# A change to a kernel

A Trainium2 kernel in raw Bass. Each change is traced through the code before it is run; then its result is given, and at the end why.

## The inputs

From the reference program:

~~~python
D_MODEL = 1024
BATCH = 1
SEQ = 512
DEPTH = 2
CHUNK = 64
D_PLE = 256
N_GROUPS = 4
GROUP_W = D_MODEL // N_GROUPS
HEAD_DIM = 64
N_HEADS_GROUP = GROUP_W // HEAD_DIM
D_FF = 2816
NORM_EPS = 1e-6
CONV_W = 4
LRU_C = 8.0
FOX_BLOCK = 128
RW_DECAY_RANK = 64
RW_A_RANK = 64
RW_GATE_RANK = 128
RW_IN_W = 3 * GROUP_W + RW_DECAY_RANK + RW_A_RANK + RW_GATE_RANK
RW_OFFSETS = (GROUP_W, 2 * GROUP_W, 3 * GROUP_W, 3 * GROUP_W + RW_DECAY_RANK,
              3 * GROUP_W + RW_DECAY_RANK + RW_A_RANK)
RW_GN_EPS = 64e-5
SW_WINDOW = 128
SW_WINDOW_CHUNKS = SW_WINDOW // CHUNK
SW_KV_HEADS = 2
KV_W = SW_KV_HEADS * HEAD_DIM
IN_WIDTHS = (GROUP_W, GROUP_W,
             GROUP_W, GROUP_W, GROUP_W, N_HEADS_GROUP,
             GROUP_W, GROUP_W, GROUP_W,
             RW_DECAY_RANK, RW_A_RANK, RW_GATE_RANK,
             GROUP_W, KV_W, KV_W)
D_IN = sum(IN_WIDTHS)
IN_OFFSETS = tuple(int(o) for o in np.cumsum(IN_WIDTHS)[:-1])
~~~

The reference program's inputs, by name, type and shape:

~~~text
x: float32 [1, 512, 1024]
p: float32 [2, 1, 512, 256]
ffn1_pre: float32 [2, 1024]
ffn1_post: float32 [2, 1024]
ffn1_wg: float32 [2, 1024, 2816]
ffn1_wu: float32 [2, 1024, 2816]
ffn1_wd: float32 [2, 2816, 1024]
mix_pre: float32 [2, 1024]
mix_post: float32 [2, 1024]
w_in: float32 [2, 1024, 2820]
lru_conv_w: float32 [2, 4, 256]
lru_conv_b: float32 [2, 256]
lru_wa: float32 [2, 4, 64, 64]
lru_ba: float32 [2, 256]
lru_wx: float32 [2, 4, 64, 64]
lru_bx: float32 [2, 256]
lru_lambda: float32 [2, 256]
fox_fb: float32 [2, 4]
rw_mu: float32 [2, 1024]
rw_w0: float32 [2, 256]
rw_w2: float32 [2, 64, 256]
rw_a0: float32 [2, 256]
rw_a2: float32 [2, 64, 256]
rw_g2: float32 [2, 128, 256]
rw_kk: float32 [2, 256]
rw_ka: float32 [2, 256]
rw_rk: float32 [2, 4, 64]
rw_ln_g: float32 [2, 256]
rw_ln_b: float32 [2, 256]
sw_sinks: float32 [2, 4]
grp_gain: float32 [2, 1024]
w_out: float32 [2, 1024, 1024]
ffn2_pre: float32 [2, 1024]
ffn2_post: float32 [2, 1024]
ffn2_wg: float32 [2, 1024, 2816]
ffn2_wu: float32 [2, 1024, 2816]
ffn2_wd: float32 [2, 2816, 1024]
pe_pre: float32 [2, 1024]
pe_wg: float32 [2, 1024, 1024]
pe_wp: float32 [2, 256, 1024]
pe_post: float32 [2, 1024]
~~~

## The kernel

This version passes the check below. Parts that the changes do not touch are left out, as marked.

~~~python
from contextlib import ExitStack
import numpy as np
import concourse.bass as bass
from concourse import mybir
F32 = mybir.dt.float32
F32R = mybir.dt.float32r
ALU = mybir.AluOpType
ACT = mybir.ActivationFunctionType
AX = mybir.AxisListType
P = 128
SEQ = 512
TB = SEQ // P
D = 1024
KD = D // P
DFF = 2816
KF = DFF // P
DEPTH = 2
GW = 256
NH = 4
HD = 64
DPLE = 256
UNIT = 2048
UP_STEPS = KF // 2
DOWN = KF // 2
FFN_UNITS = 2 * UP_STEPS + DOWN
# ... lines 26 to 37 left out
CH = 64
NCH = SEQ // CH
# ... lines 40 to 53 left out
CST = {}
_at = 0
for _n, _w in (("ident", 128), ("ones", 128), ("bones", 128), ("causal", 128), ("band", 256), ("tri", 128),
# ... lines 57 to 59 left out
NCST = _at
NCST_F32 = CST["mask4"]
# ... lines 62 to 66 left out
Y_BASE = {N_FFN1P: 0, N_MIXP: 8, N_FFN2P: 16, N_PEP: 24}
LAYER_SEMS = ["small_in", "raw0", "raw1", "hi_done", "lo_done", "unit_done", "sq_ready", "stat_mm", "ysq_rdy", "ysq_sum", "stat_post", "norm_sd",
        "norm_r", "norm_rstd", "rstd_used", "h_f", "h_hi_rdy", "h_rdy", "x_upd", "x_pool", "y_scaled", "sq_pair", "silu_done",
        "act_f", "act_hi_rdy", "act_rdy", "down_d", "y_evac", "dve_step", "act_step", "tile_evac",
        "wf_rdy", "f_mm", "f_t", "f_tr", "f_y", "f_ln", "f_lf", "c_mm", "c_rdy", "cb_mm", "cb_rdy",
        "lam_e", "lam_sp", "lru_xc", "lru_mm", "lru_gt", "lru_a", "lru_t", "lru_s", "lru_poly", "lru_th",
        "lru_y", "at_s", "at_sc", "at_max", "at_es", "at_exp", "at_p", "at_tr", "at_pt", "at_pv",
        "at_y", "z_mixed", "rw_tanh", "rw_lora", "rw_gates", "rw_cum", "rw_E", "rw_kkr", "rw_sqk", "rw_ss",
        "rw_nrm", "rw_ops", "rw_bonus", "rw_tr", "rw_tok", "rw_bon", "rw_A", "rw_am", "rw_xl", "rw_P",
        "rw_Pe", "rw_TP", "rw_updw", "rw_updt", "rw_av", "rw_avE", "rw_m1", "rw_m1E", "rw_vp", "rw_vpE", "rw_u",
        "rw_usb", "rw_x", "rw_s", "rw_y", "rw_yE", "rw_mean", "rw_ym", "rw_ysq", "rw_var", "rw_sd", "rw_kn", "rw_knb", "rw_gs", "rw_gsb",
        "rw_done", "p_in", "p_hi", "p_rdy", "pt_mm", "gate_rdy", "grp_sq", "grp_sum", "grp_mm", "grp_sd", "grp_r",
        "grp_rstd"]
ATT_UNITS = 2 * NH * TB
ATT_TICKS = 3 + ATT_UNITS + 4
R_PREP = 4
DENSE = ["R"] * 7
# ... lines 84 to 90 stand in the diff
class Buffers:
    pass
class Semaphores:
    pass
def make_semaphores(make):
    s = Semaphores()
    s.in_cst, s.in_masks, s.out_dma = make("in_cst"), make("in_masks"), make("out_dma")
    s.in_x = [make(f"in_x{n}") for n in range(KD // 2)]
    s.of_layer = [make(name) for name in LAYER_SEMS]
    (s.small_in, s.raw0, s.raw1, s.hi_done, s.lo_done, s.unit_done, s.sq_ready,
     s.stat_mm, s.ysq_rdy, s.ysq_sum, s.stat_post, s.norm_sd, s.norm_r, s.norm_rstd, s.rstd_used, s.h_f,
     s.h_hi_rdy, s.h_rdy, s.x_upd, s.x_pool, s.y_scaled, s.sq_pair, s.silu_done, s.act_f, s.act_hi_rdy, s.act_rdy,
     s.down_d, s.y_evac, s.dve_step, s.act_step, s.tile_evac, s.wf_rdy, s.f_mm, s.f_t, s.f_tr,
     s.f_y, s.f_ln, s.f_lf, s.c_mm, s.c_rdy, s.cb_mm,
     s.cb_rdy, s.lam_e, s.lam_sp, s.lru_xc, s.lru_mm, s.lru_gt, s.lru_a,
     s.lru_t, s.lru_s, s.lru_poly, s.lru_th, s.lru_y, s.at_s,
     s.at_sc, s.at_max, s.at_es, s.at_exp, s.at_p, s.at_tr, s.at_pt, s.at_pv,
# ... lines 108 to 111 left out
     s.rw_vpE, s.rw_u, s.rw_usb, s.rw_x, s.rw_s, s.rw_y, s.rw_yE, s.rw_mean,
# ... lines 113 to 115 left out
     s.grp_rstd) = s.of_layer
    return s
def host_constants():
    c = np.zeros((P, NCST), np.float32)
    i = np.arange(P)
    c[:, CST["ident"]:CST["ident"] + P] = np.eye(P)
    c[:, CST["ones"]:CST["ones"] + P] = 1
    same = (i[:, None] // CH) == (i[None, :] // CH)
# ... lines 124 to 134 left out
    first = (i[:, None] // CH) * CH + CH
    c[:, CST["band"]:CST["band"] + 2 * P] = np.where((w[None] >= first) & (w[None] < first + P), 0, NEG)
    c[:, CST["tri"]:CST["tri"] + P] = i[:, None] <= i[None, :]
    c[:, CST["reset"]:CST["reset"] + SEQ] = (np.arange(SEQ) % CH != 0)[None]
    c[:, CST["cols"]:CST["cols"] + 4] = np.array([EPS, GN_EPS, 1.0, 0.0], np.float32)[None]
    return c
def build(nc, x_in, p_in, units, small, consts, out):
    ctx = ExitStack()
    with ctx:
        def sb(name, shape, dt=F32):
            return ctx.enter_context(nc.sbuf_tensor(name, shape, dt))
        x = sb("x", [P, KD, SEQ])
        raw = sb("raw", [P, 2, UNIT])
        whi = sb("whi", [P, 2, UNIT], F32R)
        wlo = sb("wlo", [P, 2, UNIT], F32R)
        scr = sb("scr", [P, 4, SEQ])
        sm = sb("sm", [P, NSMALL])
        cst = sb("cst", [P, NCST_F32])
        masks = sb("masks", [P, NCST - NCST_F32], mybir.dt.bfloat16)
        sd = sb("sd", [P, 4 * TB])
# ... lines 155 to 161 stand in the diff
            return nc.alloc_sbuf_tensor_at(name, [P] + shape, dt, offset=base + 4 * tile_offset)
        HALF, TOP = 16 * SEQ, 38 * SEQ + 16
        h_hi, h_lo = at("h_hi", 0, [KD, SEQ], F32R), at("h_lo", 8 * SEQ, [KD, SEQ], F32R)
        y_ffn = at("y_ffn", 0, [KD, SEQ])
        act_hi = at("act_hi_t", HALF, [KF, SEQ], F32R)
        act_lo = at("act_lo_t", HALF + KF * SEQ, [KF, SEQ], F32R)
        y_mix, gate = at("y_mix", HALF, [KD, SEQ]), at("gate", HALF + 8 * SEQ, [KD, SEQ])
        ysq = [at("ysq_ffn", HALF, [KD, SEQ]), at("ysq", HALF + 16 * SEQ, [KD, SEQ])]
        p_raw = at("p_raw", 8 * SEQ, [2, SEQ])
        p_hi, p_lo = at("p_hi", 10 * SEQ, [2, SEQ], F32R), at("p_lo", 12 * SEQ, [2, SEQ], F32R)
        o = HALF
        z = at("z", o, [8, SEQ + 1]); o += 8 * (SEQ + 1)
        lg = at("lg", o, [2, SEQ]); o += 1024
        fq = at("fq", o, [2, SEQ]); o += 1024
        fk = at("fk", o, [2, SEQ]); o += 1024
        fv = at("fv", o, [TB, GW]); o += 1024
        sq = at("sq", o, [2, SEQ]); o += 1024
        sk = at("sk", o, [SEQ]); o += 512
        sv = at("sv", o, [TB, 2 * HD]); o += 512
        lx = at("lx", o, [2, SEQ + 3]); o += 2 * (SEQ + 3)
        assert o <= TOP
        def rt(name, tile, shape=None):
            return at(name, TOP + tile * SEQ, shape or [SEQ])
        kr = rt("kr", 0, [2, SEQ])
        e1, e3, e2, bg, kg, nrm, bon, gg = (rt(n, 2 + i) for i, n in enumerate(
            ("e1", "e3", "e2", "bg", "kg", "nrm", "bon", "gg")))
        tok = rt("tok", 10, [4, TB, P])
        st = rt("st", 0, [NCH, HD])
        m1, av, us, yr, vp = rt("m1", 3), rt("av", 4, [8, HD]), rt("us", 5, [8, HD]), rt("yr", 6), rt("vp", 7, [8, HD])
        gsd, ym = rt("gsd", 4), rt("ym", 7)
        am = at("am", 0, [8, 4, P])
        tm, wm, xl, pm = (at(n, 4096 + 1024 * i, [8, P]) for i, n in enumerate(("tm", "wm", "xl", "pm")))
        xc, gr, gi, la, lth = (rt(n, 14 + i) for i, n in enumerate(("xc", "gr", "gi", "la", "lth")))
        cb, prob, probT = rt("cb", 14, [2, SEQ]), rt("prob", 16, [3, SEQ]), rt("probT", 19, [2, SEQ])
        gsq = rt("gsq", 14, [6, SEQ])
        psum = ctx.enter_context(nc.psum_tensor("psum", [P, 8, SEQ], F32))
        s = make_semaphores(lambda name: ctx.enter_context(nc.semaphore(name)))
        b = Buffers()
        b.s, b.x, b.raw, b.whi, b.wlo, b.scr = s, x, raw, whi, wlo, scr
        b.psum, b.sm, b.cst, b.masks, b.sd = psum, sm, cst, masks, sd
        b.rinv, b.wf_hi, b.wf_lo, b.tiny, b.h_hi, b.h_lo = rinv, wf_hi, wf_lo, tiny, h_hi, h_lo
        b.y_ffn, b.act_hi, b.act_lo, b.y_mix, b.gate, b.p_raw = y_ffn, act_hi, act_lo, y_mix, gate, p_raw
        b.p_hi, b.p_lo, b.z, b.lx, b.lg, b.fq = p_hi, p_lo, z, lx, lg, fq
        b.fk, b.fv, b.sq, b.sk, b.sv, b.kr = fk, fv, sq, sk, sv, kr
        b.e1, b.e3, b.e2, b.bg, b.kg, b.nrm = e1, e3, e2, bg, kg, nrm
        b.bon, b.gg, b.tok, b.st, b.m1, b.av = bon, gg, tok, st, m1, av
        b.us, b.yr, b.vp, b.gsd, b.ym, b.am = us, yr, vp, gsd, ym, am
# ... lines 209 to 218 stand in the diff
    s, scr = b.s, b.scr
# ... lines 220 to 230 stand in the diff
            nc.vector.tensor_copy(b.masks[:, :], scr[:, :, :].rearrange("p a n -> p (a n)")[:, 0:NCST - NCST_F32])
def store_output(nc, out, b):
    s = b.s
    with nc.Block() as block:
        @block.sync
        def _(sp):
            for n in range(KD // 2):
                sp.dma_start(out[:, 2 * n:2 * n + 2, :], b.x[:, 2 * n:2 * n + 2, :]).then_inc(s.out_dma, 16)
            sp.wait_ge(s.out_dma, 16 * (KD // 2))
def run_layer(nc, layer, p_in, units, small, b):
    s, x, raw, whi, wlo, scr, psum = b.s, b.x, b.raw, b.whi, b.wlo, b.scr, b.psum
    h_hi, h_lo, y_ffn, y_mix, gate, act_hi, act_lo = b.h_hi, b.h_lo, b.y_ffn, b.y_mix, b.gate, b.act_hi, b.act_lo
    z, lx, lg, fq, fk, fv, sq, sk, sv = b.z, b.lx, b.lg, b.fq, b.fk, b.fv, b.sq, b.sk, b.sv
    sm, cst, sd, rinv, tiny = b.sm, b.cst, b.sd, b.rinv, b.tiny
    V, A, T = nc.vector, nc.scalar, nc.tensor
    def vec(name, j=0, w=1):
        return sm[:, VEC[name] + j:VEC[name] + j + w]
    def mat(name, a, w):
        return sm[:, SM[name] + a:SM[name] + a + w]
    def con(name, a=0, w=P):
        if CST[name] >= NCST_F32:
            return b.masks[:, CST[name] - NCST_F32 + a:CST[name] - NCST_F32 + a + w]
        return cst[:, CST[name] + a:CST[name] + a + w]
    ident, ones, bones = con("ident"), con("ones"), con("bones")
    eps, gn_eps, one = con("cols", 0, 1), con("cols", 1, 1), con("cols", 2, 1)
    YG = [lambda j: lx[:, j, 3:3 + SEQ], lambda j: fq[:, j, :], lambda j: z[:, 4 + j, 1:1 + SEQ], lambda j: fk[:, j, :]]
    SPLIT_ORDER = [0, 1, 2, 3, 6, 7, 4, 5]
# ... lines 258 to 264 stand in the diff
    rinv_a = tiny[:, 128:160]
    knorm, gnorm = tiny[:, 160:168], tiny[:, 168:176]
    def ubase(stage):
        return {0: U_FFN1, 1: U_FFN2}[stage]
    def sp_program(sp):
        sp.dma_start(sm[:, :], small[bass.ds(layer, 1)].rearrange("a p n -> (a p) n")).then_inc(s.small_in, 16)
        lu = units[bass.ds(layer, 1)].rearrange("a u p n -> (a u) p n")
        for j in range(2):
            sp.dma_start(raw[:, j, :], lu[j]).then_inc(s.raw0 if j == 0 else s.raw1, 16)
        with sp.Fori(0, NUNITS // 2 - 1) as i:
            for j in range(2):
                src = units[bass.ds(layer, 1), bass.ds(2 * i + (2 + j), 1)].rearrange("a u p n -> (a u p) n")
                sp.wait_ge(s.lo_done, 2 * i + (j + 1))
                sp.dma_start(raw[:, j, :], src).then_inc(s.raw0 if j == 0 else s.raw1, 16)
    def pool_program(pool):
        def lo(j, u):
            pool.wait_ge(s.hi_done, u + 1)
# ... lines 282 to 291 left out
        def help_norm(n, y):
            q = PRE[n]
            def add_pair(i):
                pool.wait_ge(s.sq_ready, KD * q + 2 * i + 2)
                a = 2 * (i % 2)
                nc.gpsimd.tensor_tensor(scr[:, a, :], scr[:, a, :], scr[:, a + 1, :], ALU.add).then_inc(s.sq_pair, 1)
# ... lines 298 to 312 left out
    def spread(bank, column):
        for t in range(TB):
            last = T.matmul(psum[:, bank, t * P:(t + 1) * P], column(t), ident, start=True, stop=True)
        return last
    def spread_heads(bank, values):
        for hh in range(2):
            for t in range(TB):
                last = T.matmul(psum[hh * HD:(hh + 1) * HD, bank, t * P:(t + 1) * P],
                                values[:, 2 * t + hh:2 * t + hh + 1].broadcast_to([P, HD]), ident, start=True, stop=True)
        return last
    def head_sums(bank, src):
        for t in range(TB):
            last = T.matmul(psum[:, bank, 2 * t:2 * t + 2], src[:, t * P:(t + 1) * P], bones[:, 0:P:HD],
                            start=True, stop=True)
        return last
    def pe_attention(pe):
        pe.wait_ge(s.f_t, 1)
        for t in range(TB):
            last = T.transpose(psum[:, 2, t * NH:(t + 1) * NH], b.probT[0:NH, 0, t * P:(t + 1) * P], ident[0:NH, 0:NH])
        last.then_inc(s.f_tr, 1)
# ... lines 333 to 341 stand in the diff
        for h in range(NH):
            spread(h, lambda t: ctok[:, t * NH + h:t * NH + h + 1].broadcast_to([P, P])).then_inc(s.cb_mm, 1)
        yield
        def scores(n):
            kind, h, i = n // 16, (n // 4) % 4, n % 4
            if n >= 2:
                pe.wait_ge(s.at_sc, n - 1)
            else:
                pe.wait_ge(s.cb_rdy, n + 1)
            q = slice(i * P, (i + 1) * P)
            if kind == 0:
                r = slice(HD * (h % 2), HD * (h % 2) + HD)
                w = (i + 1) * P
                T.matmul(psum[:, n % 2, 0:w], fq[r, h // 2, q], fk[r, h // 2, 0:w], start=True, stop=False)
                last = T.matmul(psum[:, n % 2, w - P:w], ident, con("causal"), start=False, stop=True)
            else:
                r = slice(HD * (h // 2), HD * (h // 2) + HD)
# ... lines 359 to 362 left out
        def key_blocks(n):
            kind, i = n // 16, n % 4
            return list(range(0, i + 1)) if kind == 0 else list(range(max(i - 1, 0), i + 1))
# ... lines 366 to 374 left out
        def weigh(n):
# ... lines 376 to 382 left out
            rows = slice(HD * (h % 2), HD * (h % 2) + HD)
            blocks = key_blocks(n)
            for j, kb in enumerate(blocks):
                v = fv[:, kb, h * HD:(h + 1) * HD] if kind == 0 else sv[:, kb, (h // 2) * HD:(h // 2) * HD + HD]
# ... lines 387 to 398 left out
    def pe_rwkv(pe):
        for p in range(2):
# ... lines 401 to 411 left out
            head_sums(7, scr[:, 0, :]).then_inc(s.rw_ss, 1)
# ... lines 413 to 416 left out
            T.matmul(psum[:, 6, :], bones, scr[:, 1, :], start=True, stop=True).then_inc(s.rw_bonus, 1)
# ... lines 418 to 420 left out
            for q, src in ((0, b.kr[:, 0, :]), (1, b.bg[:, :]), (3, z[:, 6 + p, 1:1 + SEQ]), (2, b.kg[:, :])):
                if q == 2:
                    pe.wait_ge(s.rw_bon, p + 1)
                for t in range(TB):
# ... lines 425 to 431 left out
            for q in range(8):
                hh, t = q % 2, q // 2
                r = slice(HD * hh, HD * hh + HD)
                if q >= 4:
                    pe.wait_ge(s.rw_am, 8 * p + q - 3)
                kk_r = b.kr[r, :, t * P:(t + 1) * P]
# ... lines 438 to 469 left out
            pe.wait_ge(s.rw_updw, 12 * (p + 1))
            for q in range(8):
                hh, t = q % 2, q // 2
                last = T.matmul(psum[:, 4, q * HD:(q + 1) * HD], b.am[:, q, 2, :], b.tok[:, 3, t, hh * HD:(hh + 1) * HD],
                                start=True, stop=True)
            last.then_inc(s.rw_av, 1)
            for q in range(8):
                hh, t = q % 2, q // 2
                last = T.matmul(psum[hh * HD:(hh + 1) * HD, 5, t * P:(t + 1) * P],
                                b.tok[:, 0, t, hh * HD:(hh + 1) * HD], b.wm[:, q, :], start=True, stop=True)
            last.then_inc(s.rw_m1, 1)
            yield
            pe.wait_ge(s.rw_avE, p + 1)
            for q in range(8):
                last = T.matmul(psum[:, 6, q * HD:(q + 1) * HD], b.wm[:, q, :], b.av[:, q, :], start=True, stop=True)
            last.then_inc(s.rw_vp, 1)
# ... lines 486 to 491 stand in the diff
                for hh in range(2):
                    hr = slice(hh * HD, (hh + 1) * HD)
                    last = T.matmul(psum[r, 4 + 2 * hh, 0:HD], b.m1[hr, cc * CH:(cc + 1) * CH], b.st[hr, cc, :],
                                    start=True, stop=True)
                last.then_inc(s.rw_u, 1)
                yield
                if cc < NCH - 1:
                    pe.wait_ge(s.rw_usb, 8 * p + cc + 1)
                    for hh in range(2):
                        hr = slice(hh * HD, (hh + 1) * HD)
# ... lines 502 to 520 stand in the diff
            yield
            pe.wait_ge(s.rw_ysq, p + 1)
            head_sums(5, scr[:, 0, :]).then_inc(s.rw_var, 1)
            pe.wait_ge(s.rw_gs, p + 1)
            spread_heads(4, gnorm).then_inc(s.rw_gsb, 1)
            yield
    def group_sum(bank, col, i):
        for t in range(TB):
            last = T.matmul(psum[:, bank, col + t:col + t + 1], b.gsq[:, i % 6, t * P:(t + 1) * P], ones[:, 0:1],
                            start=(i in (0, 6) and t == 0), stop=(i in (4, 7) and t == TB - 1), skip_group_check=True)
        if i in (4, 7):
            last.then_inc(s.grp_mm, 1)
    def last_rstd(pe):
        pe.wait_ge(s.grp_r, 2)
        spread(6, lambda t: rinv[:, 12 + t:13 + t].broadcast_to([P, P])).then_inc(s.grp_rstd, 1)
    def pe_groups(pe):
        pe.wait_ge(s.at_y, 4)
# ... lines 538 to 547 left out
    def pe_program(pe):
        def blk(slot, n):
            return whi[:, slot, n * P:(n + 1) * P], wlo[:, slot, n * P:(n + 1) * P]
        def mm3(dst, w, a_hi, a_lo, start, stop):
            T.matmul(dst, w[0], a_hi, start=start, stop=False)
            T.matmul(dst, w[0], a_lo, start=False, stop=False)
            return T.matmul(dst, w[1], a_hi, start=False, stop=stop)
        def mm3t(dst, a_hi, a_lo, w_hi, w_lo, start, stop):
            T.matmul(dst, a_hi, w_hi, start=start, stop=False)
            T.matmul(dst, a_hi, w_lo, start=False, stop=False)
            return T.matmul(dst, a_lo, w_hi, start=False, stop=stop)
        def stat(n, i, bank):
# ... lines 560 to 565 left out
            for t in range(TB):
                last = T.matmul(psum[:, bank, t:t + 1], scr[:, (0, 2, 0, 2, 3)[i], t * P:(t + 1) * P], ones[:, 0:1],
                                start=(i == 0 and t == 0), stop=(i == SUMS - 1 and t == TB - 1),
                                skip_group_check=True)
            last.then_inc(s.stat_mm, 1)
        def stat_post(n, bank):
# ... lines 572 to 574 left out
            for i, k in enumerate((0, KD - 2, KD - 1)):
# ... lines 576 to 579 left out
                for t in range(TB):
                    last = T.matmul(psum[:, bank, t:t + 1], sqs[:, k, t * P:(t + 1) * P], ones[:, 0:1],
                                    start=(i == 0 and t == 0), stop=(i == 2 and t == TB - 1), skip_group_check=True)
# ... lines 583 to 603 left out
        def ffn(f):
# ... lines 605 to 612 left out
                                   k == 0, k == KD - 1)
                last.then_inc(s.unit_done, 1)
            def up_unit():
                for k in range(KD):
                    for j in range(2):
                        last = mm3(psum[:, 2 + j, :], blk((u0 + 1) % 2, 2 * k + j), h_hi[:, k, :], h_lo[:, k, :],
                                   k == 0, k == KD - 1)
                last.then_inc(s.unit_done, 1)
            pe.wait_ge(s.lo_done, u0 + 1)
            gate_unit(True)
            pe.wait_ge(s.lo_done, u0 + 2)
            up_unit()
            with pe.Fori(0, UP_STEPS - 1) as i:
                pe.wait_ge(s.lo_done, 2 * i + (u0 + 3))
                pe.wait_ge(s.silu_done, i + (UP_STEPS * f + 2))
                gate_unit(False)
                pe.wait_ge(s.lo_done, 2 * i + (u0 + 4))
# ... lines 630 to 640 stand in the diff
            def act_tile(t, m, ff):
                if isinstance(m, int):
                    return t[:, 2 * m + ff, :]
                return t[:, bass.ds(2 * m + ff, 1), :].rearrange("p a n -> p (a n)")
            pe.wait_ge(s.lo_done, d0 + 1)
            pe.wait_ge(s.act_rdy, UP_STEPS * f + 2)
            down(d0 % 2, 0, True)
            with pe.Fori(0, 4) as i:
                for j in (1, 2):
                    pe.wait_ge(s.lo_done, 2 * i + (d0 + j + 1))
                    pe.wait_ge(s.act_rdy, 2 * i + (UP_STEPS * f + j + 2))
                    down((d0 + j) % 2, 2 * i + j, False)
            pe.wait_ge(s.lo_done, d0 + 10)
            pe.wait_ge(s.act_rdy, UP_STEPS * f + 11)
            down((d0 + 9) % 2, 9, False)
            pe.wait_ge(s.lo_done, d0 + 11)
            pe.wait_ge(s.act_rdy, UP_STEPS * (f + 1) + 1)
            slot = (d0 + 10) % 2
            for d in range(KD):
                for ff in range(2):
                    last = mm3(psum[:, d, :], blk(slot, ff * KD + d), act_hi[:, 20 + ff, :], act_lo[:, 20 + ff, :],
                               False, ff == 1)
                last.then_inc(s.down_d, 1)
                if d == KD - 1:
                    pe.wait_ge(s.down_d, KD * (f + 1))
                    pe.sem_inc(s.unit_done, 1)
            pe.wait_ge(s.y_evac, Y_BASE[n_post] + 1)
            stat_post(n_post, 0)
            pe.wait_ge(s.y_evac, Y_BASE[n_post] + 2)
# ... lines 670 to 675 stand in the diff
        rwkv = pe_rwkv(pe)
        for m, name in enumerate(MIX_UNITS):
            u = U_MIX + m
            bank = 2 * (m % 2)
            unit_ready(u)
            if m >= 2:
                pe.wait_ge(s.tile_evac, 2 * (m - 1))
            if name == "fv":
                for t in range(TB):
                    for k in range(KD):
                        c = slice(t * P, (t + 1) * P)
                        last = mm3t(psum[:, bank + t // 2, (t % 2) * GW:(t % 2 + 1) * GW], h_hi[:, k, c], h_lo[:, k, c],
                                    whi[:, u % 2, k * GW:(k + 1) * GW], wlo[:, u % 2, k * GW:(k + 1) * GW],
                                    k == 0, k == KD - 1)
            elif name == "skv":
                for k in range(KD):
                    mm3(psum[:, bank, :], blk(u % 2, 2 * k), h_hi[:, k, :], h_lo[:, k, :], k == 0, k == KD - 1)
                for t in range(TB):
                    for k in range(KD):
                        c = slice(t * P, (t + 1) * P)
# ... lines 696 to 714 left out
        for k in range(KD):
            last = mm3(psum[0:NH, 7, :], (b.wf_hi[:, k * NH:(k + 1) * NH], b.wf_lo[:, k * NH:(k + 1) * NH]),
# ... lines 717 to 719 left out
        turns = {"R": rwkv, "T": pe_attention(pe), "G": pe_groups(pe)}
        for turn in MERGE:
# ... lines 722 to 760 left out
    def act_attention(act, link):
# ... lines 762 to 777 left out
        act.wait_ge(s.f_y, 1)
        link(A.activation(f_e, f_y, ACT.Abs))
        link(A.activation(f_e, f_e, ACT.Exp, scale=-1.0))
        A.activation(f_e, f_e, ACT.Ln, bias=one).then_inc(s.f_ln, 1)
        yield
        yield
        for h in range(NH):
# ... lines 785 to 793 left out
    def act_rwkv(act):
        for p in range(2):
            act.wait_ge(s.rw_kkr, p + 1)
            A.activation(scr[:, 0, :], b.kr[:, 0, :], ACT.Square).then_inc(s.rw_sqk, 1)
# ... lines 798 to 812 left out
            for n, q in enumerate((0, 1, 3, 2)):
                act.wait_ge(s.rw_tr, 4 * p + n + 1)
                A.activation(b.tok[:, q, :, :].rearrange("p t n -> p (t n)"), psum[:, 4 + q, :], ACT.Copy
# ... lines 816 to 833 left out
            for cc in range(2 * NCH - 1):
                yield
            act.wait_ge(s.rw_y, p + 1)
# ... lines 837 to 839 left out
            A.activation(scr[:, 0, :], b.ym[:, :], ACT.Square).then_inc(s.rw_ysq, 1)
            yield
            act.wait_ge(s.rw_var, p + 1)
            A.activation(gnorm, psum[:, 5, 0:8], ACT.Sqrt, bias=gn_eps, scale=1.0 / HD).then_inc(s.rw_sd, 1)
            yield
    def act_groups(act):
# ... lines 846 to 854 left out
        act.wait_ge(s.rw_y, 2)
# ... lines 856 to 861 left out
    def act_program(act):
        steps = [0]
        def link(ins):
            steps[0] += 1
            ins.then_inc(s.act_step, 1)
            act.wait_ge(s.act_step, steps[0])
# ... lines 868 to 872 left out
        def hi_u(u):
            if u < NUNITS:
                hi(u % 2, 16 * (u // 2 + 1), u - 1 if u >= 2 else None)
        def square(n, k, src):
# ... lines 877 to 881 left out
            A.activation(scr[:, k % 4, :], src, ACT.Square).then_inc(s.sq_ready, 1)
        def square_post(n, k, src):
            A.activation(b.ysq[0 if n in (N_FFN1P, N_FFN2P) else 1][:, k, :], src, ACT.Square).then_inc(s.ysq_rdy, 1)
        def root(n, bank, width):
# ... lines 886 to 891 left out
            A.activation(sd[:, 0:TB], psum[:, bank, 0:TB], ACT.Sqrt, bias=eps, scale=1.0 / width).then_inc(s.norm_sd, 1)
        def h_part(n_apply, k):
            act.wait_ge(s.h_f, n_apply + 1)
            A.activation(h_hi[:, k, :], scr[:, n_apply % 4, :], ACT.Copy).then_inc(s.h_hi_rdy, 1)
# ... lines 896 to 900 left out
        def norm_of_x(n, upd, apply0):
# ... lines 902 to 908 left out
            if n == N_FFN1:
                hi_u(0)
            for k in range(KD):
                h_part(apply0 + k, k)
            if n == N_FFN1:
                hi_u(1)
        def ffn(f):
            u0 = ubase(f)
            n_post = (N_FFN1P, N_FFN2P)[f]
            with act.Fori(0, UP_STEPS) as i:
                act.wait_ge(s.unit_done, 2 * i + (u0 + 1))
                act.wait_ge(s.act_f, i + (UP_STEPS * f + 1))
                A.activation(scr[:, 0:2, :], psum[:, 0:2, :], ACT.Silu).then_inc(s.silu_done, 1)
                hi(u0 % 2, 16 * i + 16 * ((u0 + 2) // 2 + 1), None)
                act.wait_ge(s.act_f, i + (UP_STEPS * f + 2))
                A.activation(act_hi[:, bass.ds(2 * i, 2), :], scr[:, 2:4, :], ACT.Copy).then_inc(s.act_hi_rdy, 1)
                act.wait_ge(s.unit_done, 2 * i + (u0 + 2))
                hi((u0 + 1) % 2, 16 * i + 16 * ((u0 + 3) // 2 + 1), None)
            d0 = u0 + 2 * UP_STEPS
# ... lines 928 to 942 left out
            hi_u(d0 + DOWN + 1)
            root(n_post, 0, D)
        act.sem_inc(s.silu_done, 1)
        def lru_gates(j):
            for g, (dst, bias) in enumerate(((b.gr, "ba"), (b.gi, "bx"))):
# ... lines 948 to 950 left out
                A.activation(dst[:, :], psum[:, 4 + g, :], ACT.Sigmoid, bias=vec(bias, j)).then_inc(s.lru_gt, 1)
# ... lines 952 to 954 left out
            A.activation(b.lth[:, :], b.gr[:, :], ACT.Tanh, scale=la8p[:, j:j + 1]).then_inc(s.lru_a, 1)
            act.wait_ge(s.lru_a, 3 * j + 2)
            A.activation(b.gr[:, :], b.la[:, :], ACT.Square).then_inc(s.lru_a, 1)
        def lru_roots(j):
            act.wait_ge(s.lru_t, j + 1)
            A.activation(b.gr[:, :], b.gr[:, :], ACT.Sqrt).then_inc(s.lru_s, 1)
            act.wait_ge(s.lru_poly, j + 1)
            A.activation(b.lth[:, :], b.lth[:, :], ACT.Tanh, scale=float(np.sqrt(2 / np.pi))).then_inc(s.lru_th, 1)
        norm_of_x(N_FFN1, 0, 0)
        act.wait_ge(s.small_in, 16)
        A.activation(b.wf_hi[:, :], mat("wf", 0, 32), ACT.Copy).then_inc(s.wf_rdy, 1)
        link(A.activation(lam_t[0], vec("lam", 0, 2), ACT.Abs))
        A.activation(lam_t[1], lam_t[0], ACT.Exp, scale=-1.0).then_inc(s.lam_e, 1)
        ffn(0)
        norm_of_x(N_MIX, 1, 8)
        rwkv = act_rwkv(act)
        for m, name in enumerate(MIX_UNITS):
# ... lines 972 to 977 stand in the diff
            if name in ("wag", "k", "r", "v"):
                A.activation(z[:, 2 * m:2 * m + 2, 1:1 + SEQ], two, ACT.Copy).then_inc(s.tile_evac, 2)
            elif name == "lx":
                A.activation(lx[:, :, 3:3 + SEQ], two, ACT.Copy).then_inc(s.tile_evac, 2)
            elif name == "fq":
                A.activation(fq[:, :, :], two, ACT.Copy, scale=HD ** -0.5).then_inc(s.tile_evac, 2)
            elif name == "sq":
                A.activation(sq[:, :, :], two, ACT.Copy, scale=HD ** -0.5).then_inc(s.tile_evac, 2)
            elif name == "skv":
                A.activation(sk[:, :], psum[:, bank, :], ACT.Copy).then_inc(s.tile_evac, 1)
                A.activation(sv[:, :, :].rearrange("p t n -> p (t n)"), psum[:, bank + 1, :], ACT.Copy
                             ).then_inc(s.tile_evac, 1)
            else:
# ... lines 991 to 997 stand in the diff
                A.activation(z[:, 1, 1:1 + SEQ], z[:, 1, 1:1 + SEQ], ACT.Sigmoid).then_inc(s.rw_tanh, 1)
            if m == 4 or m == 5 or m == 7 or m == 8:
                next(rwkv)
            if m == 6 or m == 9:
                lru_gates(0 if m == 6 else 1)
        turns = {"R": rwkv, "T": act_attention(act, link), "G": act_groups(act)}
        for turn in MERGE:
            next(turns[turn])
        act.wait_ge(s.rw_done, 2)
        for j in range(2):
            A.activation(b.gsq[:, j, :], YG[2](j), ACT.Square).then_inc(s.grp_sq, 1)
        act.wait_ge(s.grp_mm, 2)
        A.activation(sd[:, 12:16], psum[:, 3, 12:16], ACT.Sqrt, bias=eps, scale=1.0 / GW).then_inc(s.grp_sd, 1)
        for j in range(2):
# ... lines 1012 to 1024 stand in the diff
        for d in range(KD):
            act.wait_ge(s.pt_mm, d + 1)
            A.activation(y_mix[:, d, :], psum[:, 2 + d % 4, :], ACT.Copy).then_inc(s.y_evac, 1)
            wait_x(3, d)
            square(N_PE, d, x[:, d, :])
        root(N_PE, 7, D)
        for k in range(KD):
            h_part(32 + k, k)
# ... lines 1033 to 1038 stand in the diff
                for k in range(KD):
# ... lines 1040 to 1046 stand in the diff
        dve.wait_ge(s.f_tr, 1)
        V.tensor_tensor(f_y, psum[:, 2, 0:16], vec("fb", 0, 16), ALU.add).then_inc(s.f_y, 1)
        yield
        dve.wait_ge(s.f_ln, 1)
        V.scalar_tensor_tensor(f_l, f_y, 0.0, f_e, ALU.min, ALU.subtract).then_inc(s.f_lf, 1)
        dve.wait_ge(s.c_mm, 1)
        V.tensor_copy(ctok, psum[:, 3, 0:16]).then_inc(s.c_rdy, 1)
        dve.wait_ge(s.c_rdy, 1)
        yield
        yield
        def top(n):
            kind, h, i = n // 16, (n // 4) % 4, n % 4
            w = (i + 1) * P if kind == 0 else min(i + 1, 2) * P
            dst = b.prob[:, n % 3, 0:w]
            dve.wait_ge(s.at_s, n + 1)
            if n >= 3:
                dve.wait_ge(s.at_tr, n - 2)
            elif n == 0:
                dve.wait_ge(s.cb_rdy, 4)
            if kind == 0:
                V.scalar_tensor_tensor(dst, psum[:, n % 2, 0:w], ctok[:, i * NH + h:i * NH + h + 1], key_sum[h][:, 0:w],
                                       ALU.add, ALU.add).then_inc(s.at_sc, 1)
            else:
                V.tensor_tensor(dst, psum[:, n % 2, 0:w], con("band", 2 * P - w, w), ALU.add).then_inc(s.at_sc, 1)
            dve.wait_ge(s.at_sc, n + 1)
            i = V.tensor_reduce(nmax[:, n % 4:n % 4 + 1], dst, AX.X, ALU.max, negate=True)
# ... lines 1073 to 1095 left out
    def dve_rwkv(dve, link):
        for p in range(2):
            k_, r_, v_ = (z[:, 2 * m + p, 1:1 + SEQ] for m in (1, 2, 3))
            V.tensor_scalar(b.kr[:, 0, :], k_, vec("kk", p), None, ALU.mult).then_inc(s.rw_kkr, 1)
# ... lines 1100 to 1102 left out
            link(V.tensor_tensor_scan(b.e1[:, :], con("reset", 0, SEQ), b.e3[:, :], 0.0, ALU.mult, ALU.add))
# ... lines 1104 to 1107 left out
            link(V.scalar_tensor_tensor(scr[:, 1, :], r_, vec("rk", p), b.kg[:, :], ALU.mult, ALU.mult))
# ... lines 1109 to 1114 left out
            link(V.tensor_tensor(b.kr[:, 0, :], b.kr[:, 0, :], psum[:, 7, :], ALU.mult))
            link(V.tensor_tensor(b.bg[:, :], b.kr[:, 0, :], b.bg[:, :], ALU.mult))
# ... lines 1117 to 1119 left out
            link(V.scalar_tensor_tensor(b.kr[:, 0, :], b.kr[:, 0, :], -1.0, b.e3[:, :], ALU.mult, ALU.mult))
            V.tensor_tensor(b.kr[:, 1, :], r_, b.e1[:, :], ALU.mult).then_inc(s.rw_ops, 1)
# ... lines 1122 to 1127 left out
            for q in range(8):
                dve.wait_ge(s.rw_A, 8 * p + q + 1)
                V.tensor_tensor(b.am[:, q, :, :].rearrange("p g n -> p (g n)"), psum[:, 4 + q % 4, :],
                                con("mask4", 0, 4 * P), ALU.mult).then_inc(s.rw_am, 1)
            dve.wait_ge(s.rw_am, 8 * (p + 1))
            def level(l):
                V.tensor_tensor(b.xl[:, :, :], b.am[:, :, 0, :],
                                con("level", l * P)[:, None, :].broadcast_to([P, 8, P]), ALU.mult).then_inc(s.rw_xl, 1)
# ... lines 1136 to 1138 left out
            halves = [slice(4 * half, 4 * half + 4) for half in range(2)]
# ... lines 1140 to 1164 left out
            V.memset(b.st[:, 0, :], 0.0).then_inc(s.rw_s, 1)
            yield
            dve.wait_ge(s.rw_vpE, p + 1)
            for cc in range(NCH):
                r, t = slice(64 * (cc % 2), 64 * (cc % 2) + 64), cc // 2
                dve.wait_ge(s.rw_u, 8 * p + cc + 1)
                V.tensor_tensor(b.us[r, 2 * t:2 * t + 2, :], psum[r, 4:8:2, 0:HD], b.vp[r, 2 * t:2 * t + 2, :], ALU.add
                                ).then_inc(s.rw_usb, 1)
                yield
                if cc < NCH - 1:
                    dve.wait_ge(s.rw_x, 7 * p + cc + 1)
                    dve.wait_ge(s.rw_s, 8 * p + cc + 1)
                    link(V.tensor_tensor(b.st[:, cc + 1, :], psum[:, 5, 0:HD], b.st[:, cc, :], ALU.add))
                    last = (cc + 1) * CH - 1
                    V.tensor_scalar(b.st[:, cc + 1, :], b.st[:, cc + 1, :], b.e1[:, last:last + 1], None, ALU.mult
# ... lines 1180 to 1183 left out
            V.scalar_tensor_tensor(b.ym[:, :], psum[:, 4, :], -1.0 / HD, b.yr[:, :], ALU.mult, ALU.add
# ... lines 1185 to 1215 left out
    def dve_program(dve):
        steps = [0]
        def link(ins):
            steps[0] += 1
            ins.then_inc(s.dve_step, 1)
            dve.wait_ge(s.dve_step, steps[0])
        def invert(n):
# ... lines 1223 to 1225 left out
            V.reciprocal(rinv[:, 0:TB], sd[:, 0:TB]).then_inc(s.norm_r, 1)
# ... lines 1227 to 1235 left out
        def apply(n, tiles, bank, apply0, gain):
            dve.wait_ge(s.norm_rstd, n + 1)
            cnt = len(tiles)
            for k in range(cnt + 1):
                if k < cnt:
                    src, g, _ = tiles[k]
                    i = V.scalar_tensor_tensor(scr[:, (apply0 + k) % 4, :], src, g, psum[:, bank, :], ALU.mult, ALU.mult)
# ... lines 1243 to 1246 left out
                if k >= 1:
                    dst = tiles[k - 1][2]
                    dve.wait_ge(s.h_hi_rdy, apply0 + k)
                    V.tensor_tensor(h_lo[:, dst, :], scr[:, (apply0 + k - 1) % 4, :], h_hi[:, dst, :], ALU.subtract
# ... lines 1251 to 1267 left out
        def ffn(f):
            with dve.Fori(0, UP_STEPS) as i:
                dve.wait_ge(s.silu_done, i + (UP_STEPS * f + 2))
                dve.wait_ge(s.unit_done, 2 * i + (ubase(f) + 2))
                dve.wait_ge(s.act_rdy, i + (UP_STEPS * f + 1))
                V.tensor_tensor(scr[:, 2:4, :], scr[:, 0:2, :], psum[:, 2:4, :], ALU.mult).then_inc(s.act_f, 1)
                dve.wait_ge(s.act_hi_rdy, i + (UP_STEPS * f + 1))
                V.tensor_tensor(act_lo[:, bass.ds(2 * i, 2), :], scr[:, 2:4, :], act_hi[:, bass.ds(2 * i, 2), :],
                                ALU.subtract).then_inc(s.act_rdy, 1)
        dve.sem_inc(s.act_f, 1)
# ... lines 1278 to 1306 left out
        invert(N_FFN1)
        dve.wait_ge(s.small_in, 16)
        apply_x(N_FFN1, 0, "ffn1_pre")
        dve.wait_ge(s.wf_rdy, 1)
        V.tensor_tensor(b.wf_lo[:, :], mat("wf", 0, 32), b.wf_hi[:, :], ALU.subtract).then_inc(s.wf_rdy, 1)
        dve.wait_ge(s.lam_e, 1)
        e, w, w2, acc = lam_t[1], lam_t[2], lam_t[3], lam_t[4]
        link(V.tensor_scalar(w, e, 2.0, None, ALU.add))
        link(V.reciprocal(w2, w))
        link(V.tensor_tensor(w, w2, e, ALU.mult))
        link(V.tensor_tensor(w2, w, w, ALU.mult))
        link(V.memset(acc, 1.0 / 19))
        for n in range(17, 0, -2):
            link(V.tensor_tensor(acc, acc, w2, ALU.mult))
            link(V.tensor_scalar(acc, acc, 1.0 / n, None, ALU.add))
        link(V.tensor_tensor(acc, acc, w, ALU.mult))
        link(V.tensor_scalar(w, vec("lam", 0, 2), -1.0, 0.0, ALU.mult, ALU.max))
# ... lines 1324 to 1329 stand in the diff
        add_squares(N_FFN1P)
        invert(N_FFN1P)
        residual(N_FFN1P, y_ffn, 1, True, 1)
        invert(N_MIX)
        apply_x(N_MIX, 8, "mix_pre")
        dve.wait_ge(s.down_d, KD)
        link(V.memset(z[:, :, 0:1], 0.0))
        link(V.memset(lx[:, :, 0:3], 0.0))
        for m in range(4):
            dve.wait_ge(s.tile_evac, 2 * (m + 1))
            link(V.tensor_tensor(scr[:, 2:4, :], z[:, 2 * m:2 * m + 2, 0:SEQ], z[:, 2 * m:2 * m + 2, 1:1 + SEQ],
                                 ALU.subtract))
            for j in range(2):
                V.scalar_tensor_tensor(z[:, 2 * m + j, 1:1 + SEQ], scr[:, 2 + j, :], vec("mu", 2 * m + j),
                                       z[:, 2 * m + j, 1:1 + SEQ], ALU.mult, ALU.add).then_inc(s.z_mixed, 1)
            dve.wait_ge(s.z_mixed, 2 * (m + 1))
        rwkv = dve_rwkv(dve, link)
# ... lines 1347 to 1358 left out
        V.tensor_copy(b.probT[0:NH, 0, :], psum[0:NH, 7, :]).then_inc(s.f_t, 1)
        turns = {"R": rwkv, "T": dve_attention(dve, link), "G": dve_groups(dve)}
        for turn in MERGE:
# ... lines 1362 to 1398 left out
    with nc.Block() as block:
        @block.sync
        def _(sp):
            sp_program(sp)
# ... lines 1403 to 1414 left out
def kernel(**inputs):
# ... lines 1416 to 1422 left out
    def ffn_units(wg, wu, wd):
        for i in range(UP_STEPS):
# ... lines 1425 to 1432 left out
    for l in range(DEPTH):
        w_in = a["w_in"][l]
        todo = list(ffn_units(a["ffn1_wg"][l], a["ffn1_wu"][l], a["ffn1_wd"][l]))
        for name in MIX_UNITS:
            if name == "sq":
                w = w_in[:, 2308:2564].reshape(D, NH, HD)[:, [0, 2, 1, 3]].reshape(D, GW)
# ... lines 1439 to 1442 left out
        todo += list(ffn_units(a["ffn2_wg"][l], a["ffn2_wu"][l], a["ffn2_wd"][l]))
# ... lines 1444 to 1464 left out
        for h in range(NH):
            r, c = HD * (h % 2), P * (h // 2) + HD * (h % 2)
            small[l, r:r + HD, SM["bda"] + c:SM["bda"] + c + HD] = a["lru_wa"][l, h]
            small[l, r:r + HD, SM["bdx"] + c:SM["bdx"] + c + HD] = a["lru_wx"][l, h]
# ... lines 1469 to 1471 left out
        small[l, :, SM["wf"]:SM["wf"] + 32] = cols(w_in, 1280, NH)
# ... lines 1473 to 1485 left out
~~~

## The check

Each version is built for the chip and then run in the instruction-level simulator with its race detector on. The run must end, and the outputs must be finite and agree with the reference within bounds. A version can fail by a data race, a semaphore race, a deadlock, NaN or inf, wrong values, a read of memory that it has not written, or a refusal by the build. The simulator fills memory that was never written with NaN and refuses most reads of bytes that still belong to an earlier tile.

## Change 1, to the kernel above

~~~diff
--- before.py
+++ after.py
@@ -84,7 +84,7 @@
 CHAIN = ["R", "T"] * (2 + 2 * NCH - 1)
 TAIL = ["R", "T"] * 3
 PREP = ["R", "T", "T"] * R_PREP
-MERGE = ["R", "T", "R", "T", "R", "T"] + DENSE[3:] + CHAIN + TAIL + PREP + DENSE
+MERGE = ["T", "R", "T", "R", "T"] + DENSE[2:] + CHAIN + TAIL + PREP + DENSE
 _left = ATT_TICKS - MERGE.count("T")
 MERGE += ["R", "T"] * _left + ["G"] + ["R"] * 2 + ["G"] + ["R"] * 2 + ["G"]
 MERGE += ["R"] * (2 * (R_PREP + 7 + 2 + 2 * NCH - 1 + 3) - R_PREP - MERGE.count("R") - 2) + ["G", "R", "R"]
@@ -155,7 +155,7 @@
         rinv = sb("rinv", [P, 4 * TB])
         wf_hi = sb("wf_hi", [P, KD * NH], F32R)
         wf_lo = sb("wf_lo", [P, KD * NH], F32R)
-        tiny = sb("tiny", [P, 176])
+        tiny = sb("tiny", [P, 204])
         base = nc.sbuf_base
         sb("arena", [P, 60 * SEQ])
         def at(name, tile_offset, shape, dt=F32):
@@ -209,10 +209,11 @@
         b.tm, b.wm, b.xl, b.pm, b.xc, b.gr = tm, wm, xl, pm, xc, gr
         b.gi, b.la, b.lth, b.cb, b.prob, b.probT, b.gsq, b.ysq = gi, la, lth, cb, prob, probT, gsq, ysq
         load_input(nc, x_in, consts, b)
+        layer_range = range(s.of_layer[0].num, s.of_layer[-1].num + 1)
+        assert [sem.num for sem in s.of_layer] == list(layer_range)
         with nc.Fori(0, DEPTH) as layer:
             run_layer(nc, layer, p_in, units, small, b)
-            for sem in s.of_layer:
-                nc.sync.sem_clear(sem)
+            nc.sync.sem_clear(layer_range)
             nc.all_engine_barrier()
         store_output(nc, out, b)
 def load_input(nc, x_in, consts, b):
@@ -220,11 +221,12 @@
     with nc.Block() as block:
         @block.sync
         def _(sp):
-            sp.dma_start(scr[:, :, :].rearrange("p a n -> p (a n)")[:, 0:NCST - NCST_F32], consts[:, NCST_F32:NCST]
-                         ).then_inc(s.in_masks, 16)
-            sp.dma_start(b.cst[:, :], consts[:, 0:NCST_F32]).then_inc(s.in_cst, 16)
             for n in range(KD // 2):
                 sp.dma_start(b.x[:, 2 * n:2 * n + 2, :], x_in[:, 2 * n:2 * n + 2, :]).then_inc(s.in_x[n], 16)
+                if n == 0:
+                    sp.dma_start(scr[:, :, :].rearrange("p a n -> p (a n)")[:, 0:NCST - NCST_F32],
+                                 consts[:, NCST_F32:NCST]).then_inc(s.in_masks, 16)
+                    sp.dma_start(b.cst[:, :], consts[:, 0:NCST_F32]).then_inc(s.in_cst, 16)
         @block.vector
         def _(dve):
             dve.wait_ge(s.in_masks, 16)
@@ -258,7 +260,9 @@
     key_sum = [b.cb[:, 0, :], b.cb[:, 1, :], scr[:, 2, :], scr[:, 3, :]]
     la8n, la8p = tiny[:, 0:2], tiny[:, 2:4]
     lam_t = [tiny[:, 4 + 2 * i:6 + 2 * i] for i in range(6)]
-    f_y, f_e, f_l, ctok = (tiny[:, 16 + 16 * i:32 + 16 * i] for i in range(4))
+    f_y, f_e, ctok = (tiny[:, 16 + 16 * i:32 + 16 * i] for i in range(3))
+    f_pad = tiny[:, 176:204]
+    f_l = f_pad[:, 12:28]
     nsink, nmax, esink = tiny[:, 80:84], tiny[:, 84:88], tiny[:, 88:92]
     kam1 = tiny[:, 92:94]
     rsum = tiny[:, 96:128]
@@ -333,9 +337,8 @@
         yield
         pe.wait_ge(s.f_lf, 1)
         for t in range(TB):
-            for t2 in range(t + 1):
-                last = T.matmul(psum[:, 3, t * NH:(t + 1) * NH], con("tri") if t2 == t else ones,
-                                f_l[:, t2 * NH:(t2 + 1) * NH], start=(t2 == 0), stop=(t2 == t))
+            last = T.matmul(psum[:, 3, 0:TB * NH], con("tri") if t == 0 else ones,
+                            f_pad[:, (TB - 1 - t) * NH:(2 * TB - 1 - t) * NH], start=(t == 0), stop=(t == TB - 1))
         last.then_inc(s.c_mm, 1)
         yield
         pe.wait_ge(s.c_rdy, 1)
@@ -486,6 +489,17 @@
             yield
             pe.wait_ge(s.rw_m1E, p + 1)
             pe.wait_ge(s.rw_vpE, p + 1)
+            def outputs(t):
+                for hh in range(2):
+                    hr = slice(hh * HD, (hh + 1) * HD)
+                    q = 2 * t + hh
+                    for cc in (2 * t, 2 * t + 1):
+                        r = slice(cc % 2 * CH, (cc % 2 + 1) * CH)
+                        dst = psum[hr, 7, cc * CH:(cc + 1) * CH]
+                        T.matmul(dst, b.us[:, q, :], b.am[:, q, 1, r], start=True, stop=False)
+                        T.matmul(dst, b.tok[:, 3, t, hr], b.am[:, q, 3, r], start=False, stop=False)
+                        last = T.matmul(dst, b.st[hr, cc, :], b.kr[hr, 1, cc * CH:(cc + 1) * CH], start=False, stop=True)
+                return last
             for cc in range(NCH):
                 r, t = slice(64 * (cc % 2), 64 * (cc % 2) + 64), cc // 2
                 pe.wait_ge(s.rw_s, 8 * p + cc + 1)
@@ -502,19 +516,11 @@
                         T.matmul(psum[hr, 5, 0:HD], b.tok[r, 1, t, hr], b.us[r, 2 * t + hh, :], start=True, stop=False)
                         last = T.matmul(psum[hr, 5, 0:HD], b.tok[r, 2, t, hr], b.tok[r, 3, t, hr], start=False, stop=True)
                     last.then_inc(s.rw_x, 1)
+                    if cc % 2:
+                        outputs(cc // 2)
                     yield
             pe.wait_ge(s.rw_usb, 8 * (p + 1))
-            for hh in range(2):
-                hr = slice(hh * HD, (hh + 1) * HD)
-                for t in range(TB):
-                    q = 2 * t + hh
-                    for cc in (2 * t, 2 * t + 1):
-                        r = slice(cc % 2 * CH, (cc % 2 + 1) * CH)
-                        dst = psum[hr, 7, cc * CH:(cc + 1) * CH]
-                        T.matmul(dst, b.us[:, q, :], b.am[:, q, 1, r], start=True, stop=False)
-                        T.matmul(dst, b.tok[:, 3, t, hr], b.am[:, q, 3, r], start=False, stop=False)
-                        last = T.matmul(dst, b.st[hr, cc, :], b.kr[hr, 1, cc * CH:(cc + 1) * CH], start=False, stop=True)
-            last.then_inc(s.rw_y, 1)
+            outputs(TB - 1).then_inc(s.rw_y, 1)
             yield
             pe.wait_ge(s.rw_yE, p + 1)
             T.matmul(psum[:, 4, :], bones, b.yr[:, :], start=True, stop=True).then_inc(s.rw_mean, 1)
@@ -630,11 +636,12 @@
                 pe.wait_ge(s.act_f, i + (UP_STEPS * f + 2))
                 up_unit()
             d0 = u0 + 2 * UP_STEPS
-            pe.wait_ge(s.silu_done, UP_STEPS * (f + 1) + 1)
-            pe.wait_ge(s.act_f, UP_STEPS * (f + 1) + 1)
             def down(slot, m, start):
                 for ff in range(2):
-                    for d in range(KD):
+                    for d in (4, 5, 6, 7, 0, 1, 2, 3):
+                        if start and ff == 0 and d == 0:
+                            pe.wait_ge(s.silu_done, UP_STEPS * (f + 1) + 1)
+                            pe.wait_ge(s.act_f, UP_STEPS * (f + 1) + 1)
                         last = mm3(psum[:, d, :], blk(slot, ff * KD + d), act_tile(act_hi, m, ff), act_tile(act_lo, m, ff),
                                    start and ff == 0, False)
                 last.then_inc(s.unit_done, 1)
@@ -670,6 +677,7 @@
             rstd(n_post, 1)
         def unit_ready(u):
             pe.wait_ge(s.lo_done, u + 1)
+        pe.wait_ge(s.in_cst, 16)
         norm(N_FFN1)
         ffn(0)
         norm(N_MIX)
@@ -972,6 +980,7 @@
             u = U_MIX + m
             if m == 7 or m == 10:
                 lru_roots(0 if m == 7 else 1)
+            hi_u(u + 2)
             act.wait_ge(s.unit_done, u + 1)
             bank = 2 * (m % 2)
             two = psum[:, bank:bank + 2, :]
@@ -991,7 +1000,6 @@
                 dst = {"lg": lg, "fk": fk}.get(name)
                 dst = dst[:, :, :] if dst is not None else fv[:, :, :].rearrange("p (a t) n -> p a (t n)", a=2)
                 A.activation(dst, two, ACT.Copy).then_inc(s.tile_evac, 2)
-            hi_u(u + 2)
             if m == 2:
                 act.wait_ge(s.z_mixed, 2)
                 A.activation(z[0:64, 0, 1:1 + SEQ], z[0:64, 0, 1:1 + SEQ], ACT.Tanh).then_inc(s.rw_tanh, 1)
@@ -1012,13 +1020,13 @@
             group_hi(act, 6 + j, 4 + j)
         for m in range(4):
             u = U_OUT + m
+            hi_u(u + 2)
             act.wait_ge(s.unit_done, u + 1)
             for j in range(2):
                 d = 2 * m + j
                 bank = 2 * (m % 2) + j
                 square_post(N_MIXP, d, psum[:, bank, :])
                 A.activation(y_mix[:, d, :], psum[:, bank, :], ACT.Copy, scale=vec("mix_post", d)).then_inc(s.y_evac, 1)
-            hi_u(u + 2)
         root(N_MIXP, 7, D)
         norm_of_x(N_FFN2, 2, 24)
         ffn(1)
@@ -1033,6 +1041,7 @@
         hi_u(U_WP + 2)
         for m in range(4):
             u = U_WG + m
+            hi_u(u + 2)
             act.wait_ge(s.unit_done, u + 1)
             if m == 0:
                 act.wait_ge(s.y_evac, Y_BASE[N_PEP] + KD)
@@ -1040,7 +1049,6 @@
                     square_post(N_PEP, k, y_mix[:, k, :])
             for j in range(2):
                 A.activation(gate[:, 2 * m + j, :], psum[:, 2 * (m % 2) + j, :], ACT.Sigmoid).then_inc(s.gate_rdy, 1)
-            hi_u(u + 2)
             if m == 1:
                 root(N_PEP, 7, D)
     def dve_attention(dve, link):
@@ -1324,6 +1332,7 @@
         link(V.scalar_tensor_tensor(acc, acc, 2.0, w, ALU.mult, ALU.add))
         link(V.tensor_scalar(la8n, acc, -8.0, None, ALU.mult))
         V.tensor_scalar(la8p, acc, 8.0, None, ALU.mult).then_inc(s.lam_sp, 1)
+        link(V.memset(f_pad[:, 0:12], 0.0))
         link(V.tensor_scalar(nsink, vec("sink", 0, 4), -1.0, None, ALU.mult))
         link(V.tensor_scalar(kam1, vec("ka", 0, 2), -1.0, 1.0, ALU.mult, ALU.add))
         ffn(0)
~~~

### Trace

Step 1, inventory in diff order.
- `MERGE`: the head becomes T,R,T,R,T + `DENSE[2:]`.
- `tiny`: 176 to 204 columns.
- Layer semaphores: one `sem_clear(layer_range)` plus an assert.
- `load_input`: masks and cst DMAs follow the first x DMA.
- `f_l` moves into `f_pad` at tiny 176:204; `ctok` moves to 48:64.
- Cumulative gate sum: four matmuls of 16 columns into bank 3.
- `outputs(t)`: bank 7 matmuls move into the chain.
- `down`: bank order 4..7, 0..3, with two waits moved inside.
- PE gains `wait_ge(s.in_cst, 16)`.
- ACT: `hi_u(u + 2)` precedes the `unit_done` wait in three loops.
- DVE gains `memset(f_pad[:, 0:12])`.

Step 2, `MERGE`. The old head has 3 T and 3+4=7 R; the new one has 3 T and 2+5=7 R. Every later count (`_left`, the final R term) is unchanged. PE, ACT and DVE walk the same list, so T tick i meets T tick i. PE tick 1 waits `f_t` and posts `f_tr`; DVE answers `f_y`; ACT posts `f_ln`. Tick 2 on PE waits `f_lf`, which DVE posts in its tick 2 before waiting `c_mm`. No T wait needs an R tick in these lines.
Does the earlier T1 overwrite bank 2 before unit m=9 is evacuated from it? `f_t` comes from DVE after the copy of bank 7; the preceding lines of DVE and PE are left out. ACT evacuates m=9 before `lru_gates(1)`, so any DVE wait on that gate result orders it, but the deciding wait is not printed. T3 spreads into banks 0..3: it waits `c_rdy`, which follows `f_ln`, issued by ACT after all mix evacuations. That closes banks 0 and 1, and bank 3 at T2 is closed through `f_lf` as well.

Step 3, does T3, now one R earlier, clash with R's third dense tick? T3 leads to `key_sum` in scr 2 and 3 and `cb`. The printed R lines use scr 0 and 1 and banks 4 to 7. Dense ticks 4 to 7 already ran after T3. Tick 3's left-out lines are not visible; no printed line touches scr 2 or 3.

Step 4, `tiny`. Users: la8n 0:2, la8p 2:4, lam_t 4:16, f_y 16:32, f_e 32:48, ctok 48:64, nsink 80:84, nmax 84:88, esink 88:92, kam1 92:94, rsum 96:128, rinv_a 128:160, knorm 160:168, gnorm 168:176, f_pad 176:204. Nothing overlaps. Growth is 112 bytes; the full total needs `NSMALL` and `NCST`, which are left out. 816 bytes remain a multiple of 16 and of the fp32 size; `base` is read after `tiny`, so the aliases move together.

Step 5, gate sum. `f_l = f_pad[:, 12:28]`. t=0: columns 12:28 with `tri`. t=1: 8:24 with `ones`, so output block b receives f block b-1. t=2: 4:20, t=3: 0:16. Block 3 gets tri·f3+f2+f1+f0; block 0 gets tri·f0 plus zeros. That equals the old sum. Start is on t=0 only, over all 16 columns, and stop on t=3. Are columns 0:12 written first? `link(V.memset(f_pad[:, 0:12], 0.0))` completes in DVE before the FFN, and PE waits `f_lf` from the same engine much later. Written and ordered; the second layer's memset follows the barrier.

Step 6, clear. The semaphores of `LAYER_SEMS` are made in one comprehension, after `in_cst`, `in_masks`, `out_dma` and `in_x`, so their numbers run on if the allocator counts upward; the assert states exactly that. `in_cst` lies outside the range, so its wait at 16 also holds in layer 1. The clear stands where the loop of clears stood, after `run_layer` and before the all-engine barrier. Whether `sem_clear` takes a range is not printed.

Step 7, load order. Each DMA keeps its own semaphore: DVE waits `in_masks` before reading scr. cst is read by PE through `ones`; `pe.wait_ge(s.in_cst, 16)` now stands before `norm(N_FFN1)`. The ACT root's `eps` comes after PE statistics, hence after that wait. x still uses `in_x[n]`. Closed.

Step 8, `outputs` in the chain. For cc=1, t=0: are all operands ready? `us[:, 0:2, :]` needs both row halves, written at cc=0 (rows 0:64) and cc=1 (rows 64:128). PE has waited `rw_usb >= 8p+2`. `st[hr, 0]` and `st[hr, 1]`: PE waited `rw_s >= 8p+2`, and the memset gives the first count. `am`, `tok` and `kr` were already read by this stage. cc=3 gives t=1 and cc=5 gives t=2. cc=7 fails `cc < NCH - 1`; `outputs(3)` follows `rw_usb >= 8(p+1)` and carries `rw_y`. Four calls times 4 destinations = 16 blocks, as before.
Python names: `r`, `hr`, `cc` and `last` inside `outputs` are local, so the chain's `r` survives; `rw_x` is attached before the call.

Step 9, bank 7 early. Who last read it? The dense stage's reader of bank 7 is DVE. The `rw_usb` wait shows that DVE has passed all its inversion work. The `rw_m1E` and `rw_vpE` waits stand before the chain; their engine is left out, but `rw_vpE` is a wait on DVE, which suggests ACT posts it. During the chain DVE reads `psum[r, 4:8:2]`, banks 4 and 6, and bank 5, never 7. Does a start clear a partial sum? The Trainium skill's PSUM page says `first_mm` clears bits, not data, over bank and quadrants. Each group runs start, middle, stop with no other bank 7 group open; finished data stays. The printed attention uses banks 0 to 3, and the R prep already used bank 7 beside T ticks.

Step 10, `down`. Removed waits: `silu_done` and `act_f` at UP_STEPS*(f+1)+1. They guard banks 0,1 (read by Silu) and 2,3 (read by the DVE multiply). New order: d=4..7 go first; at d=0, ff=0, both waits stand before any write of banks 0..3. Banks 4..7 held earlier results, whose readers finished before `h_rdy` let the gate units run. Each bank still starts at ff=0. The `Fori` calls pass start False, needing no wait. `act_rdy >= UP_STEPS*f+2` covers tile 0. The last step's `down_d` order is untouched.

Step 11, `hi_u(u + 2)` early. It calls `hi(slot, 16*..., u + 1)`; the third argument has the value of the `unit_done` wait that frees the slot. The body of `hi` is left out, but FFN calls pass None precisely after an explicit `unit_done` wait, so the argument supplies that wait. Can raw be missing for ever? SP loads unit u+2 after `lo_done >= u+1`, and unit u could not have run without it. No dependence on the evacuation arises. For units past `NUNITS` it does nothing, and the explicit wait follows.

Step 12, weighing. No certain fault appears. The riskiest new access is the bank 7 write in mid-chain, closed by `pe.wait_ge(s.rw_usb, ...)` together with `rw_vpE`. Remaining doubt lies in T1's write of bank 2 against unit m=9, and in the range form of `sem_clear`. The forecast is a pass.

Verdict before the run: it passes the check (chance of passing: 82 in 100).

### Result

The version was refused by the build.

~~~text
AssertionError: SBUF tensor h_hi_49 offset=103408 not aligned to 32
  line 1491, in kernel: build(nc, *args)
  line 164, in build: h_hi, h_lo = at("h_hi", 0, [KD, SEQ], F32R), at("h_lo", 8 * SEQ, [KD, SEQ], F32R)
  line 162, in at: return nc.alloc_sbuf_tensor_at(name, [P] + shape, dt, offset=base + 4 * tile_offset)
~~~

## Trying a fix

The message says that `h_hi`, placed by `at` at tile offset 0, starts at byte 103408, which is not a multiple of 32: 103408 = 3231 * 32 + 16. At tile offset 0 that start is `base` itself, read from `nc.sbuf_base` straight after `tiny`. The change widened `tiny` from 176 columns, 704 bytes = 22 * 32, to 204 columns, 816 bytes = 25 * 32 + 16. So `base` moved by 112 bytes, from 103296, which is a multiple of 32. Step 4 tested 816 against 16, not 32. A repair can end `tiny` on a multiple of 32 bytes: 208 columns give 832. `f_pad` still needs 28 adjacent columns, and the freed 64:80 offer only 16. Padding at `tiny` leaves `base` and every alias formula alone; the printed offsets added to `base` are already multiples of 32.

~~~diff
--- before.py
+++ after.py
@@ -156,5 +156,5 @@
         wf_hi = sb("wf_hi", [P, KD * NH], F32R)
         wf_lo = sb("wf_lo", [P, KD * NH], F32R)
-        tiny = sb("tiny", [P, 204])
+        tiny = sb("tiny", [P, 208])
         base = nc.sbuf_base
         sb("arena", [P, 60 * SEQ])
~~~

`base` becomes 103424 = 3232 * 32, so `h_hi` and the other aliases are aligned again. The arena of 122880 bytes then ends at 226304, below the 229376 active bytes of a partition. Columns 204:208 are never read. The remaining risk is a fault hidden behind the refusal: the range form of `sem_clear`, bank 2 at the earlier T tick, or bank 7 in the chain. A pass is likelier. Chance of passing: 84 in 100.

The patched version passed the check.

The run confirms that 208 columns remove the refusal and that the check, race detector included, accepts every other part of the change; the patched version was not run on a chip. The patch cures the fault for the check. `act_lo` ends exactly at tile offset `60 * SEQ`. That columns 204:208 are never read rests in part on left-out lines: no printed line names those columns.

## Why change 1 failed

The rule comes from the build: a tensor placed with `alloc_sbuf_tensor_at` as `at` calls it here must have an offset that is a multiple of 32 bytes. No printed line of the kernel rounds `base` to such a multiple. Before the change `base` happened to be such a multiple, and the printed tile offsets keep it.

On a chip. The build refuses this version, so no program exists and nothing reaches a chip.

On a chip. The build refuses this version, so no program exists and nothing reaches a chip.

The trace in hindsight. Step 4 visited the right place and closed it wrongly: "816 bytes remain a multiple of 16 and of the fp32 size; `base` is read after `tiny`, so the aliases move together." It assumed that a multiple of 16 is enough, and that moving together is harmless. A common shift carries a misalignment to every alias through `offset=base + 4 * tile_offset`.

The printed sizes hinted at a grain coarser than the element size, though rounding up to 16 bytes and to 32 bytes gives the same `TOP`. `TOP = 38 * SEQ + 16` is 19472 words, or 77888 bytes, a multiple of 32, while `z`, `lg` and the others through `lx` end at word 19470. The Trainium skill's SBUF page gives element-size alignment for operands; the build's rule for placed tensors is stricter.

Step 12 then placed the remaining doubt on bank 2 and the range form of `sem_clear`, and left the shifted base out. The patched version keeps both of those, so neither failed this check.

To carry over. When the tensor allocated straight before the base of a hand-placed arena is read changes size, compute the growth in bytes modulo 32, since `alloc_sbuf_tensor_at`, called as `at` calls it here, refuses an offset that is not a multiple of 32. Here 28 added fp32 columns shift the base by 112 bytes, and 32 added columns shift it by 128.
